# RMS statistics moved behind the first projection, broadcast on chip by matmul instead of through DRAM, and the token projections reordered

A Trainium2 kernel in Tile, reviewed for correctness before it was run.

## The reference

~~~python
import jax, jax.numpy as jnp
from jax import lax
import numpy as np
D_MODEL = 1024
BATCH = 1
SEQ = 1024
DEPTH = 1
SSM_WIDTH = D_MODEL // 2
SSM_GROUP = 16
SSM_GROUPS = SSM_WIDTH // SSM_GROUP
SSM_STATE = 64
NSA_HEADS = 8
NSA_KV_GROUPS = 2
HEADS_PER_GROUP = NSA_HEADS // NSA_KV_GROUPS
HEAD_DIM = 64
NSA_WIDTH = NSA_HEADS * HEAD_DIM
CMP_STRIDE = 16
CMP_BLOCK = 2 * CMP_STRIDE
CMP_HIDDEN = 2 * HEAD_DIM
SEL_BLOCK = 64
SEL_TOP_K = 16
WINDOW = 512
Q_BLOCK = 128
D_FF = 4 * D_MODEL
N_MIXERS = 2
KV_WIDTH = 3 * 2 * NSA_KV_GROUPS * HEAD_DIM
IN_WIDTH = SSM_WIDTH + NSA_WIDTH + KV_WIDTH + 3 * NSA_HEADS + N_MIXERS * D_MODEL
EPS = 1e-6
NEG_INF = -1e30
FORCE_BONUS = 1e4
kernel_name = "hybrid_s5_nsa_gated_block"
def rmsnorm(x, g):
    xf = x.astype(jnp.float32)
    y = xf * lax.rsqrt(jnp.mean(xf * xf, axis=-1, keepdims=True) + EPS)
    return (y * g.astype(jnp.float32)).astype(x.dtype)
def masked_softmax(s, mask):
    s = jnp.where(mask, s.astype(jnp.float32), NEG_INF)
    p = jax.nn.softmax(s, axis=-1)
    return jnp.where(mask, p, 0.0)
def alibi_slopes():
    h = jnp.arange(1, NSA_HEADS + 1, dtype=jnp.float32)
    return jnp.exp2(-8.0 * h / NSA_HEADS).reshape(NSA_KV_GROUPS, HEADS_PER_GROUP, 1, 1)
def s5_mixer(u, a_re, a_im, log_dt, b_re, b_im, c_re, c_im, d_skip, w_glu, b_glu):
    bsz, s, _ = u.shape
    f32 = jnp.float32
    ug = u.astype(f32).reshape(bsz, s, SSM_GROUPS, SSM_GROUP)
    ar = a_re.astype(f32)
    ai = a_im.astype(f32)
    dt = jnp.exp(log_dt.astype(f32))[:, None]
    mag = jnp.exp(ar * dt)
    abar_re = mag * jnp.cos(ai * dt)
    abar_im = mag * jnp.sin(ai * dt)
    den = ar * ar + ai * ai
    nr = abar_re - 1.0
    fr = (nr * ar + abar_im * ai) / den
    fi = (abar_im * ar - nr * ai) / den
    br = b_re.astype(f32)
    bi = b_im.astype(f32)
    bbar_re = fr[..., None] * br - fi[..., None] * bi
    bbar_im = fr[..., None] * bi + fi[..., None] * br
    bu_re = jnp.einsum('bsgc,gpc->bsgp', ug, bbar_re)
    bu_im = jnp.einsum('bsgc,gpc->bsgp', ug, bbar_im)
    a_seq_re = jnp.broadcast_to(abar_re, (1, s, SSM_GROUPS, SSM_STATE))
    a_seq_im = jnp.broadcast_to(abar_im, (1, s, SSM_GROUPS, SSM_STATE))
    def combine(left, right):
        a1r, a1i, b1r, b1i = left
        a2r, a2i, b2r, b2i = right
        return (a2r * a1r - a2i * a1i, a2r * a1i + a2i * a1r,
                a2r * b1r - a2i * b1i + b2r, a2r * b1i + a2i * b1r + b2i)
    _, _, xr, xi = lax.associative_scan(combine, (a_seq_re, a_seq_im, bu_re, bu_im), axis=1)
    y = (jnp.einsum('bsgp,gcp->bsgc', xr, c_re.astype(f32))
         - jnp.einsum('bsgp,gcp->bsgc', xi, c_im.astype(f32))
         + d_skip.astype(f32).reshape(SSM_GROUPS, SSM_GROUP) * ug).reshape(bsz, s, SSM_WIDTH)
    yg = jax.nn.gelu(y)
    out = yg * jax.nn.sigmoid(yg @ w_glu.astype(f32) + b_glu.astype(f32))
    return out.astype(u.dtype)
def compress_blocks(tok, pe, w1, w2):
    bsz, g, s, d = tok.shape
    chunks = tok.reshape(bsz, g, s // CMP_STRIDE, CMP_STRIDE, d)
    blocks = jnp.concatenate([chunks[:, :, :-1], chunks[:, :, 1:]], axis=3) + pe
    flat = blocks.reshape(bsz, g, s // CMP_STRIDE - 1, CMP_BLOCK * d)
    return jax.nn.gelu(flat @ w1) @ w2
def nsa_mixer(q, kv, gate_logits, cmp_pe_k, cmp_pe_v, cmp_wk1, cmp_wk2, cmp_wv1, cmp_wv2,
              q_norm_g, k_norm_g):
    bsz, s, _ = q.shape
    G, HG, d = NSA_KV_GROUPS, HEADS_PER_GROUP, HEAD_DIM
    f32 = jnp.float32
    q = rmsnorm(q.reshape(bsz, s, G, HG, d), q_norm_g).transpose(0, 2, 3, 1, 4)
    kv = kv.reshape(bsz, s, 3, 2, G, d).transpose(2, 3, 0, 4, 1, 5)
    kc = rmsnorm(compress_blocks(kv[0, 0], cmp_pe_k, cmp_wk1, cmp_wk2), k_norm_g[0])
    vc = compress_blocks(kv[0, 1], cmp_pe_v, cmp_wv1, cmp_wv2)
    n_cmp = kc.shape[2]
    n_sel = s // SEL_BLOCK
    k_top = min(SEL_TOP_K, n_sel)
    ks = rmsnorm(kv[1, 0], k_norm_g[1]).reshape(bsz, G, n_sel, SEL_BLOCK, d)
    vs = kv[1, 1].reshape(bsz, G, n_sel, SEL_BLOCK, d)
    pad = ((0, 0), (0, 0), (WINDOW, 0), (0, 0))
    kw = jnp.pad(rmsnorm(kv[2, 0], k_norm_g[2]), pad)
    vw = jnp.pad(kv[2, 1], pad)
    gates = jax.nn.sigmoid(gate_logits.reshape(bsz, s, 3, G, HG).astype(f32))
    gates = gates.astype(q.dtype).transpose(0, 3, 4, 1, 2)
    slopes = alibi_slopes()
    scale = HEAD_DIM ** -0.5
    c_end = (jnp.arange(n_cmp) * CMP_STRIDE + CMP_BLOCK - 1).astype(f32)
    blk_ids = jnp.arange(n_sel)
    bi = jnp.arange(bsz)[:, None, None, None]
    gi = jnp.arange(G)[None, :, None, None]
    sel_off = jnp.arange(SEL_BLOCK)
    win_off = jnp.arange(Q_BLOCK + WINDOW)
    def query_block(i):
        qs = i * Q_BLOCK
        qb = lax.dynamic_slice_in_dim(q, qs, Q_BLOCK, axis=3)
        gb = lax.dynamic_slice_in_dim(gates, qs, Q_BLOCK, axis=3)
        t = qs + jnp.arange(Q_BLOCK)
        tf = t.astype(f32)
        dist_c = tf[:, None] - c_end[None, :]
        sc = jnp.einsum('bghqd,bgcd->bghqc', qb, kc).astype(f32) * scale - slopes * dist_c
        pc = masked_softmax(sc, dist_c >= 0)
        o_cmp = jnp.einsum('bghqc,bgcd->bghqd', pc.astype(vc.dtype), vc)
        imp = jnp.pad(pc.sum(axis=2), ((0, 0), (0, 0), (0, 0), (0, 1)))
        chunks = imp.reshape(bsz, G, Q_BLOCK, n_sel, SEL_BLOCK // CMP_STRIDE)
        prev = jnp.pad(chunks[..., :-1, -1], ((0, 0), (0, 0), (0, 0), (1, 0)))
        imp_sel = chunks.sum(axis=-1) + prev
        cur = t // SEL_BLOCK
        valid = blk_ids[None, :] <= cur[:, None]
        forced = ((blk_ids[None, :] == 0) | (blk_ids[None, :] == cur[:, None])
                  | (blk_ids[None, :] == cur[:, None] - 1))
        imp_sel = jnp.where(valid, imp_sel + jnp.where(forced, FORCE_BONUS, 0.0), NEG_INF)
        _, idx = lax.top_k(imp_sel, k_top)
        k_g = ks[bi, gi, idx].reshape(bsz, G, Q_BLOCK, k_top * SEL_BLOCK, d)
        v_g = vs[bi, gi, idx].reshape(bsz, G, Q_BLOCK, k_top * SEL_BLOCK, d)
        pos = (idx[..., None] * SEL_BLOCK + sel_off).reshape(bsz, G, Q_BLOCK, k_top * SEL_BLOCK)
        dist_s = (t[None, None, :, None] - pos).astype(f32)[:, :, None]
        ss = jnp.einsum('bghqd,bgqkd->bghqk', qb, k_g).astype(f32) * scale - slopes * dist_s
        ps = masked_softmax(ss, dist_s >= 0)
        o_slc = jnp.einsum('bghqk,bgqkd->bghqd', ps.astype(v_g.dtype), v_g)
        kwb = lax.dynamic_slice_in_dim(kw, qs, Q_BLOCK + WINDOW, axis=2)
        vwb = lax.dynamic_slice_in_dim(vw, qs, Q_BLOCK + WINDOW, axis=2)
        s_pos = qs - WINDOW + win_off
        dist_w = t[:, None] - s_pos[None, :]
        mask_w = (dist_w >= 0) & (dist_w < WINDOW) & (s_pos[None, :] >= 0)
        sw = jnp.einsum('bghqd,bgkd->bghqk', qb, kwb).astype(f32) * scale - slopes * dist_w.astype(f32)
        pw = masked_softmax(sw, mask_w)
        o_win = jnp.einsum('bghqk,bgkd->bghqd', pw.astype(vwb.dtype), vwb)
        return gb[..., 0:1] * o_cmp + gb[..., 1:2] * o_slc + gb[..., 2:3] * o_win
    out = lax.map(query_block, jnp.arange(s // Q_BLOCK))
    return out.transpose(1, 0, 4, 2, 3, 5).reshape(bsz, s, NSA_WIDTH)
def setup_inputs(seed: int = 0) -> dict:
    key = jax.random.key(seed)
    ks = jax.random.split(key, 32)
    L = DEPTH
    f32 = jnp.float32
    def nrm(k, shape, scale):
        return jax.random.normal(k, shape, f32) * scale
    return {
        'x': nrm(ks[0], (BATCH, SEQ, D_MODEL), 1.0),
        'norm1_g': 1.0 + nrm(ks[1], (L, D_MODEL), 0.02),
        'w_in': nrm(ks[2], (L, D_MODEL, IN_WIDTH), D_MODEL ** -0.5),
        'ssm_a_re': -0.5 + nrm(ks[3], (L, SSM_GROUPS, SSM_STATE), 0.01),
        'ssm_a_im': np.pi * jnp.arange(SSM_STATE, dtype=f32) + nrm(ks[4], (L, SSM_GROUPS, SSM_STATE), 0.01),
        'ssm_log_dt': jax.random.uniform(ks[5], (L, SSM_GROUPS), f32, np.log(1e-3), np.log(1e-1)),
        'ssm_b_re': nrm(ks[6], (L, SSM_GROUPS, SSM_STATE, SSM_GROUP), (2 * SSM_GROUP) ** -0.5),
        'ssm_b_im': nrm(ks[7], (L, SSM_GROUPS, SSM_STATE, SSM_GROUP), (2 * SSM_GROUP) ** -0.5),
        'ssm_c_re': nrm(ks[8], (L, SSM_GROUPS, SSM_GROUP, SSM_STATE), SSM_STATE ** -0.5),
        'ssm_c_im': nrm(ks[9], (L, SSM_GROUPS, SSM_GROUP, SSM_STATE), SSM_STATE ** -0.5),
        'ssm_d': nrm(ks[10], (L, SSM_WIDTH), 1.0),
        'ssm_w_glu': nrm(ks[11], (L, SSM_WIDTH, SSM_WIDTH), SSM_WIDTH ** -0.5),
        'ssm_b_glu': nrm(ks[12], (L, SSM_WIDTH), 0.01),
        'cmp_pe_k': nrm(ks[13], (L, CMP_BLOCK, HEAD_DIM), 0.1),
        'cmp_pe_v': nrm(ks[14], (L, CMP_BLOCK, HEAD_DIM), 0.1),
        'cmp_wk1': nrm(ks[15], (L, CMP_BLOCK * HEAD_DIM, CMP_HIDDEN), (CMP_BLOCK * HEAD_DIM) ** -0.5),
        'cmp_wk2': nrm(ks[16], (L, CMP_HIDDEN, HEAD_DIM), CMP_HIDDEN ** -0.5),
        'cmp_wv1': nrm(ks[17], (L, CMP_BLOCK * HEAD_DIM, CMP_HIDDEN), (CMP_BLOCK * HEAD_DIM) ** -0.5),
        'cmp_wv2': nrm(ks[18], (L, CMP_HIDDEN, HEAD_DIM), CMP_HIDDEN ** -0.5),
        'q_norm_g': 1.0 + nrm(ks[19], (L, HEAD_DIM), 0.02),
        'k_norm_g': 1.0 + nrm(ks[20], (L, 3, HEAD_DIM), 0.02),
        'w_proj_ssm': nrm(ks[21], (L, SSM_WIDTH, D_MODEL), SSM_WIDTH ** -0.5),
        'w_proj_nsa': nrm(ks[22], (L, NSA_WIDTH, D_MODEL), NSA_WIDTH ** -0.5),
        'w_out': nrm(ks[23], (L, D_MODEL, D_MODEL), D_MODEL ** -0.5),
        'norm2_g': 1.0 + nrm(ks[24], (L, D_MODEL), 0.02),
        'w_up': nrm(ks[25], (L, D_MODEL, D_FF), D_MODEL ** -0.5),
        'w_down': nrm(ks[26], (L, D_FF, D_MODEL), D_FF ** -0.5),
    }
def reference(x, norm1_g, w_in, ssm_a_re, ssm_a_im, ssm_log_dt, ssm_b_re, ssm_b_im, ssm_c_re, ssm_c_im,
              ssm_d, ssm_w_glu, ssm_b_glu, cmp_pe_k, cmp_pe_v, cmp_wk1, cmp_wk2, cmp_wv1, cmp_wv2,
              q_norm_g, k_norm_g, w_proj_ssm, w_proj_nsa, w_out, norm2_g, w_up, w_down):
    bsz, s, _ = x.shape
    o1 = SSM_WIDTH
    o2 = o1 + NSA_WIDTH
    o3 = o2 + KV_WIDTH
    o4 = o3 + 3 * NSA_HEADS
    for l in range(DEPTH):
        h = rmsnorm(x, norm1_g[l])
        hp = h @ w_in[l]
        y_ssm = s5_mixer(hp[..., :o1], ssm_a_re[l], ssm_a_im[l], ssm_log_dt[l], ssm_b_re[l], ssm_b_im[l],
                         ssm_c_re[l], ssm_c_im[l], ssm_d[l], ssm_w_glu[l], ssm_b_glu[l])
        y_nsa = nsa_mixer(hp[..., o1:o2], hp[..., o2:o3], hp[..., o3:o4], cmp_pe_k[l], cmp_pe_v[l],
                          cmp_wk1[l], cmp_wk2[l], cmp_wv1[l], cmp_wv2[l], q_norm_g[l], k_norm_g[l])
        gate = jax.nn.sigmoid(hp[..., o4:].reshape(bsz, s, N_MIXERS, D_MODEL))
        merged = gate[..., 0, :] * (y_ssm @ w_proj_ssm[l]) + gate[..., 1, :] * (y_nsa @ w_proj_nsa[l])
        x = x + merged @ w_out[l]
        h2 = rmsnorm(x, norm2_g[l])
        x = x + jnp.square(jax.nn.relu(h2 @ w_up[l])) @ w_down[l]
    return x
_drawn_inputs = setup_inputs
def setup_inputs(seed=0):
    import zlib
    import numpy as np
    out = dict(_drawn_inputs(seed))
    spreads = {}
    factors = {'norm1_g': 7.113,
     'ssm_a_re': 64.0,
     'ssm_a_im': 2.967,
     'ssm_log_dt': 3.092,
     'ssm_b_re': 15.166,
     'ssm_b_im': 14.762,
     'ssm_c_re': 14.832,
     'ssm_c_im': 15.044,
     'ssm_b_glu': 64.0,
     'cmp_pe_k': 8.0,
     'cmp_pe_v': 8.559,
     'q_norm_g': 8.0,
     'k_norm_g': 8.0,
     'norm2_g': 8.594}
    for name, (base, spread) in spreads.items():
        noise = np.random.default_rng([zlib.crc32(name.encode()), seed]).standard_normal(out[name].shape)
        drawn = base * np.exp(spread * noise) if base else spread * noise
        out[name] = __import__('jax').numpy.asarray(drawn.astype(out[name].dtype))
    for name, factor in factors.items():
        out[name] = (out[name] * factor).astype(out[name].dtype)
    return out
~~~

## The kernel before

This version passed the check below.

Parts that the change does not touch are left out, as marked.

~~~python
from contextlib import ExitStack
import numpy as np
import concourse.bass as bass
import concourse.tile as tile
from concourse import mybir
from concourse._compat import with_exitstack
F32 = mybir.dt.float32
F32R = mybir.dt.float32r
I32 = mybir.dt.int32
AF = mybir.ActivationFunctionType
ALU = mybir.AluOpType
AX = mybir.AxisListType
PSUM = bass.MemoryType.PSUM
DRAM = bass.MemoryType.DRAM
EPS = 1e-6
NEG = -1e30
MAGIC = 12582912.0
GC = 0.7978845608028654
TWO_PI = 6.283185307179586
CH = 1.2734375
BC = ("u2b", "u3b", "hps", "cps", "ctp", "kp", "ip", "yp", "ktp", "qp", "op", "wT2", "wT3", "wB22", "dnc")
NH = 8
NBC = dict(b=2, c=2)
PERIOD = 6
FILL = 0.55
PB = 9
CY = 4
ATT = dict(op=("o", 1), b=("p", 3), c=("p", 3))
LAG = 2
QSTEP = 4
NP0 = 2
SLOPES = [2.0 ** -(h + 1) for h in range(8)]
@with_exitstack
def hybrid_block(ctx: ExitStack, tc: tile.TileContext, A, out):
    nc = tc.nc
    PE, ACT, DVE, POOL, SP = nc.tensor, nc.scalar, nc.vector, nc.gpsimd, nc.sync
    def pool(name, es=ctx, bufs=1, **kw):
        if kw.get("space") is None:
            kw["reuse_waits"] = "tile"
        return es.enter_context(tc.tile_pool(name=name, bufs=bufs, **kw))
    const = pool("const")
    dram = pool("dram", space=DRAM)
    psS = pool("psS", bufs=2, space=PSUM)
    pses = [ExitStack()]
# ... lines 45 to 51 left out
    def S_tile(name, shape=(128, 1024)):
        return psS.tile(list(shape), F32, tag="S", name=name)
    def B_tile(name, shape=(128, 512)):
        tag = "c" if name in BC else "b"
        tag, n = tags[0].get(name, tags[0].get(tag, (tag, NBC[tag])))
        return psB[0].tile(list(shape), F32, tag=tag, bufs=n, name=name)
    def load(p, name, shape, tag=None):
        t = p.tile(list(shape), F32, name="c_" + name, tag=tag or "c_" + name)
        SP.dma_start(out=t, in_=A[name])
        return t
    def mm3(o, lh, ll, rh, rl, first, last):
        PE.matmul(out=o, lhsT=lh, rhs=rh, start=first, stop=False)
        PE.matmul(out=o, lhsT=lh, rhs=rl, start=False, stop=False)
        PE.matmul(out=o, lhsT=ll, rhs=rh, start=False, stop=last)
    def tt(e, o, a, b, op):
        e.tensor_tensor(out=o, in0=a, in1=b, op=op)
# ... lines 68 to 84 left out
    def rsqrt(p, dst, a, tag):
        sh = list(a.shape)
        i = p.tile(sh, I32, name=tag + "i")
        t = p.tile(sh, F32, name=tag + "t")
# ... lines 89 to 91 left out
        for it in range(3):
            mul(DVE, t, y, y)
            stt(t, t, -0.5, a, ALU.mult, ALU.mult)
            stt(dst if it == 2 else y, t, 1.5, y, ALU.add, ALU.mult)
    g1 = load(const, "g1", (128, 8))
    warm = const.tile([128, 1], F32, name="warm")
    DVE.memset(warm, 0.0)
# ... lines 99 to 101 left out
    cB = pool("cB", caes, side="right")
    cA = pool("cA", caas, side="right")
    rstd = cA.tile([128, 8], F32, name="rstd")
    rbc = cB.tile([128, 1024], F32, name="rbc")
    gates = cA.tile([128, 8, 24], F32, name="gates")
    class Weights:
        def __init__(self, p, size, nr, nh):
            self.p, self.size, self.nr, self.nh = p, size, nr, nh
        def get(self, name, src, lo_eng=None, parts=1):
            n = int(np.prod(src.shape[1:]))
            raw = self.p.tile([128, self.size], F32, tag="wr", bufs=self.nr, name=name + "r")
            h = self.p.tile([128, self.size], F32R, tag="wh", bufs=self.nh, name=name + "h")
            l = self.p.tile([128, self.size], F32R, tag="wl", bufs=self.nh, name=name + "l")
# ... lines 115 to 118 left out
            if len(src.shape) == 3:
                return tuple(t[:, :n].rearrange("p (a b) -> p a b", a=src.shape[1]) for t in (h, l))
            return h[:, :n], l[:, :n]
    uD = dram.tile([4, 8, 16, 8, 128], F32, name="uD")
    yD = dram.tile([4, 8, 16, 8, 128], F32, name="yD")
    cD = dram.tile([2, 128, 1024], F32, name="cD")
    oD = dram.tile([4, 128, 1024], F32, name="oD")
    xD = dram.tile([8, 128, 1024], F32, name="xD")
    sD = dram.tile([2, 1024], F32, name="sD")
    hD = dram.tile([32, 128, 1024], F32, name="hD")
    pD = dram.tile([8, 128, 1024], F32, name="pD")
    gD = dram.tile([16, 128, 1024], F32, name="gD")
    rD = dram.tile([1024], F32, name="rD")
    rsD = dram.tile([8, 128], F32, name="rsD")
    rbD = dram.tile([8, 16, 128], F32, name="rbD")
    rU = cA.tile([128, 128], F32, name="rU")
    wes = ExitStack()
    W = Weights(pool("w", wes), 536, 2, NH)
    qkvD = dram.tile([2, 8, 128, 512], F32, name="qkvD")
    p1 = ExitStack()
    hp = pool("hT", p1)
    hTh = [hp.tile([128, 1024], F32R, name=f"hTh{k}") for k in range(8)]
    hTl = [hp.tile([128, 1024], F32R, name=f"hTl{k}") for k in range(8)]
    xp = pool("xs", p1, bufs=2)
    ms6 = [cA.tile([128, 8, 6], F32, name=f"ms6{g}") for g in range(2)]
    kch, kcl = (cA.tile([128, 2, 64], F32R, name=n) for n in ("kch", "kcl"))
    Vc = cA.tile([128, 2, 2, 64], F32R, name="Vc")
    def xtile(name):
        return xp.tile([128, 1024], F32, tag="xs", name=name)
    s5es = ExitStack()
    cp = pool("cmp", s5es)
    sp = pool("s5p", s5es)
    s5 = pool("s5", s5es, bufs=2)
    ups = [S_tile("u0"), S_tile("u1")]
    ups += [(B_tile(f"u{m}a"), B_tile(f"u{m}b")) for m in (2, 3)]
    def ubank(m, half):
        return ups[m][:, half * 512:(half + 1) * 512] if m < 2 else ups[m][half][:, :]
    HALVES = [slice(0, 512), slice(512, 1024)]
    ss = cA.tile([128, 8], F32, name="ss")
    ss2 = cA.tile([128, 2, 8], F32, name="ss2")
    for k in range(8):
        xs = xtile("xs")
        if k:
            wh, wl = W.get("wu", A["wu"][k], DVE)
        for sl in HALVES if k == 0 else [slice(0, 1024)]:
            tc.keep_in_program_order(SP.dma_start(out=xs[:, sl], in_=A["xT"][k * 128:(k + 1) * 128, sl]))
            split_scaled(hTh[k][:, sl], hTl[k][:, sl], xs[:, sl], g1[:, k:k + 1])
            if k + sl.start == 0:
                wh, wl = W.get("wu", A["wu"][k], DVE, NP0)
        for half, m in ([(h, m) for h in range(2) for m in (2, 3, 0, 1)] if k == 0 else [(h, m) for m in (2, 3, 0, 1) for h in range(2)]):
                ms = slice(m * 128, (m + 1) * 128)
                mm3(ubank(m, half), wh[:, ms], wl[:, ms],
                    hTh[k][:, HALVES[half]], hTl[k][:, HALVES[half]], k == 0, k == 7)
        if k == 7:
            break
        for t in ((0, 1) if k == 0 else (k + 1,)):
            for hf, sl in enumerate(HALVES):
                xt = s5.tile([128, 512], F32, tag=("Ct", "St")[hf], name="xt")
                SP.dma_start(out=xt, in_=A["x"][t * 128:(t + 1) * 128, sl])
                act(xt, xt, AF.Square, accum_out=ss2[:, hf, t:t + 1])
    with tc.high_priority():
        tt(DVE, ss, ss2[:, 0], ss2[:, 1], ALU.add)
        ts(DVE, ss, ss, 1.0 / 1024, ALU.mult, EPS, ALU.add)
        rsqrt(cA, rstd, ss[:], "r1")
        SP.dma_start(out=rD[:].rearrange("(t p) -> p t", p=128), in_=rstd, allow_slow_non_contiguous=True)
        SP.dma_start(out=rbc, in_=rD[:].partition_broadcast(128))
        SP.dma_start(out=rsD[:], in_=rD[:].rearrange("(k s) -> s k", s=8), allow_slow_non_contiguous=True)
        SP.dma_start(out=rbD[:], in_=rsD[:].unsqueeze(1).to_broadcast([8, 16, 128]))
        SP.dma_start(out=rU, in_=rbD[:].rearrange("s c k -> (s c) k"))
    ident = load(cA, "ident", (128, 128))
    ar = load(sp, "a_re", (128, 32))
    ai = load(sp, "a_im", (128, 32))
    ldt = load(sp, "log_dt", (128, 32))
    B1 = load(sp, "b1", (128, 32, 16))
    B2 = load(sp, "b2", (128, 32, 16))
    C1 = load(sp, "c1", (128, 32, 16))
    C2 = load(sp, "c2", (128, 32, 16))
    sgn = load(sp, "sgn", (128, 2))
    eD = load(sp, "dsk", (16, 32, 16))
    kidx = load(sp, "kidx", (128, 128))
    hpi = sp.tile([128, 1], F32, name="hpi")
    DVE.memset(hpi, TWO_PI / 4)
    mul(POOL, eD, eD, ident[0:16, None, 0:16].to_broadcast([16, 32, 16]))
    ts(POOL, C1, C1, sgn[:, 0:1], ALU.mult, 1.0, ALU.mult)
    ts(POOL, C2, C2, -1.0, ALU.mult, 1.0, ALU.mult)
    ts(POOL, B2, B2, sgn[:, 1:2], ALU.mult, 1.0, ALU.mult)
    def sm(name):
        return sp.tile([128, 32], F32, name=name)
# ... lines 207 to 211 left out
    e_i = sp.tile([128, 32], I32, name="e_i")
# ... lines 213 to 257 left out
    Pr = sp.tile([128, 9, 32], F32, name="Pr")
    Pi = sp.tile([128, 9, 32], F32, name="Pi")
    Gr = sp.tile([128, 8, 32], F32, name="Gr")
    Gi = sp.tile([128, 8, 32], F32, name="Gi")
    cx1 = s5.tile([128, 8, 32], F32, tag="p1", bufs=1, name="cx1")
    cx2 = s5.tile([128, 8, 32], F32, tag="p2", bufs=1, name="cx2")
# ... lines 264 to 278 left out
    for a, n in ((1, 1), (2, 2), (4, 4)):
        bb = lambda P: P[:, a:a + 1, :].to_broadcast([128, n, 32])
        cmul(Pr[:, a + 1:a + 1 + n, :], Pi[:, a + 1:a + 1 + n, :], Pr[:, 1:1 + n, :], Pi[:, 1:1 + n, :], bb(Pr), bb(Pi), n)
    fr, fi, den = sm("fr"), sm("fi"), sm("den")
# ... lines 283 to 289 left out
    tt(DVE, fr, fr, e_p, ALU.add)
    mul(DVE, fr, fr, den)
    mul(DVE, fi, ai_, ar)
    mul(DVE, e_p, nr, ai)
    tt(DVE, fi, fi, e_p, ALU.subtract)
    mul(DVE, fi, fi, den)
    for s in range(8):
        POOL.tensor_copy(out=Gr[:, s, :], in_=Pr[:, 7 - s, :])
        POOL.tensor_copy(out=Gi[:, s, :], in_=Pi[:, 7 - s, :])
    Fr, Fi = sp.tile([128, 8, 32], F32, name="Fr"), sp.tile([128, 8, 32], F32, name="Fi")
    cmul(Fr, Fi, Gr, Gi, fr[:, None, :].to_broadcast([128, 8, 32]), fi[:, None, :].to_broadcast([128, 8, 32]), 8)
    Gr, Gi = Fr, Fi
    for m in (2, 3, 0, 1):
        uT = xp.tile([128, 8, 128], F32, tag="xs", name="uT")
        for half in range(2):
            src = ubank(m, half).rearrange("p (k s) -> p s k", s=8)
            dst = uT[:, :, half * 64:(half + 1) * 64]
            if half == 0:
                act(dst, src)
            else:
                DVE.tensor_copy(out=dst, in_=src)
        SP.dma_start(out=uD[m].rearrange("s c g k -> (c g) s k"), in_=uT)
    gl = cA.tile([128, 8, 24], F32, name="gl")
    def wblock(name):
        return [W.get(name, A[name][j]) for j in range(4)]
    def proj_tok(ws, g, c0):
        n = 268 if g == 0 else 256
        na, j0 = (4, 0) if c0 == 0 else (2, 4)
        for t in range(8):
            ps = B_tile("pj")
            o = ps[:, :n]
            sl = slice(t * 128, (t + 1) * 128)
            for k in range(8):
                h, l = ws[k // 2]
                PE.matmul(out=o, lhsT=hTh[k][:, sl], rhs=h[:, k % 2, :], start=k == 0, stop=False)
                PE.matmul(out=o, lhsT=hTl[k][:, sl], rhs=h[:, k % 2, :], start=False, stop=False)
                PE.matmul(out=o, lhsT=hTh[k][:, sl], rhs=l[:, k % 2, :], start=False, stop=k == 7)
            rw = xp.tile([128, 256], F32, tag="rw", bufs=4, name="rw")
            act(rw, ps[:, 0:256], scale=rstd[:, t:t + 1])
            SP.dma_start(out=qkvD[g, t, :, c0:c0 + 256], in_=rw)
            if g == 0:
                j = 0 if c0 == 0 else 12
                ts(DVE, gl[:, t, j:j + 12], ps[:, 256:268], rstd[:, t:t + 1], ALU.mult)
            sq = xp.tile([128, 4, 64], F32, tag="sq", bufs=2, name="sq")
            act(sq[:, 0:na, :], rw[:, 0:na * 64].rearrange("p (a d) -> p a d", a=na), AF.Square)
            DVE.tensor_reduce(out=ms6[g][:, t, j0:j0 + na], in_=sq[:, 0:na, :], axis=AX.X, op=ALU.add)
            yield 1
    def proj_gate(ws):
        for m in range(16):
            w, ws = ws, gate_weights(m + 1) if m < 15 else None
            if m == 14:
                wlast.append(wblock("wq1"))
            for half, sl in enumerate(HALVES):
                ps = B_tile("gt")
                for k in range(8):
                    h, l = w[k // 4]
                    mm3(ps, h[:, k % 4, :], l[:, k % 4, :], hTh[k][:, sl], hTl[k][:, sl], k == 0, k == 7)
                gt = xp.tile([128, 512], F32, tag="gt", bufs=2, name="gt")
                mul(DVE, gt, ps, rbc[:, sl])
                SP.dma_start(out=gD[m][:, sl], in_=gt)
                yield 1
    def gate_weights(m):
        return [W.get("wm", A["wm"][m][:, 4 * i:4 * i + 4, :]) for i in range(2)]
    def proj_cmp(ws):
        for j in range(2):
            ps = S_tile("ck")
            js = slice(j * 128, (j + 1) * 128)
            for half in range(2):
                for k in range(8):
                    h, l = ws[k // 2]
                    mm3(ps[:, HALVES[half]], h[:, k % 2, js], l[:, k % 2, js],
                        hTh[k][:, HALVES[half]], hTl[k][:, HALVES[half]], k == 0, k == 7)
                yield 2
            cT = xtile("cT")
            mul(DVE, cT, ps, rbc)
            SP.dma_start(out=cD[j], in_=cT)
            stored.append(j)
            if j == 0:
                active.insert(0, cmp_all())
    def cmp_stage(j, nm):
        w1 = [xtile("w1")[:].rearrange("p (a b) -> p a b", a=8) for _ in range(2)]
        for hf in range(2):
            SP.dma_start(out=w1[hf], in_=A["w1" + nm][:, 8 * hf:8 * hf + 8, :])
        w2 = load(cp, "w2" + nm, (128, 64), tag="w2")
        pe = load(cp, "pe" + nm, (128, 16), tag="pe")
        ct = cp.tile([128, 2, 1024], F32, tag="ct", name="ct")
        src = cD[j].rearrange("(g d) t -> d g t", g=2)
# ... lines 377 to 380 left out
        cv = ct[:].rearrange("p g (n i a) -> p g n i a", i=8, a=2)[:, :, :, :, 0]
        hps = B_tile("hps", (128, 2, 64))
        for i in range(16):
            if i % 8 == 0:
                for g in range(2):
                    tt(DVE, cv[:, g], cv[:, g], pe[:, None, i:i + 8].to_broadcast([128, 64, 8]), ALU.add)
            if i == 0:
                tt(DVE, pe[:, 8:16], pe[:, 8:16], pe[:, 0:8], ALU.subtract)
            PE.matmul(out=hps[:, :, 0:63], lhsT=w1[i // 8][:, i % 8, :], rhs=ct[:, :, 2 * i:2 * i + 993:16], start=i == 0, stop=i == 15)
        y = cp.tile([128, 2, 63], F32, name="cy")
        w = cp.tile([128, 2, 63], F32, name="cw")
        hid = cp.tile([128, 2, 64], F32, name="hid")
# ... lines 393 to 403 left out
        yield
        cps_ = B_tile("cps", (64, 2, 64))
        for g in range(2):
            PE.matmul(out=cps_[:, g, :], lhsT=hid[:, g, :], rhs=w2, start=True, stop=True)
        if nm == "v":
            act(Vc[0:64, :, 0, :], cps_)
            tt(DVE, Vc[0:64, :, 1, :], cps_, Vc[0:64, :, 0, :].bitcast(F32), ALU.subtract)
            act(Vc[64:128], Vc[0:64].bitcast(F32))
            return
        kc = cp.tile([64, 2, 64], F32, name="kc")
        kd = cp.tile([64, 2, 2, 64], F32, name="ckd")
        kq = kd[:, :, 0, :]
        kr = cp.tile([64, 2], F32, name="kr")
        act(kc, cps_)
        yield
        mul(DVE, kq, kc, kc)
        DVE.tensor_reduce(out=kr, in_=kq, axis=AX.X, op=ALU.add)
        ts(DVE, kr, kr, 1.0 / 64, ALU.mult, EPS, ALU.add)
        rsqrt(cp, kr, kr[:], "ckr")
        mul(DVE, kd, kc[:, :, None, :].to_broadcast([64, 2, 2, 64]), kr[:, :, None, None].to_broadcast([64, 2, 2, 64]))
        yield
        yield
        tp = B_tile("ctp", (128, 2, 64))
        for g in range(2):
            PE.transpose(out=tp[:, g, :], in_=kd[:, g].rearrange("p a d -> p (a d)"), identity=ident[0:64, 0:64])
        split_scaled(kch, kcl, tp, gk[:, 0:1])
    NB = 4
    def s5_batch(gb):
        gs = slice(gb * NB, gb * NB + NB)
        CW = NB * 128
        def st(tag, name, n=CW, bufs=2):
            return s5.tile([128, n], F32, tag=tag, name=name, bufs=bufs)
# ... lines 436 to 439 left out
        def pw(P, a, n):
            return P[:, a:a + n, gs].rearrange("p t g -> p g t")[:, :, :, None].to_broadcast([128, NB, n, 16])
        def cc(M, n):
            return M[:, gs, None, :].to_broadcast([128, NB, n, 16])
        def gg(g):
            return slice(g * 128, (g + 1) * 128)
        Ct, St = st("Ct", "Ct"), st("St", "St")
        q1, q2 = st("p1", "q1", bufs=1), st("p2", "q2", bufs=1)
        kb = kidx[:, None, :].to_broadcast([128, NB, 128])
        mul(DVE, v3(q1), kb, fh[:, gs, None].to_broadcast([128, NB, 128]))
        mul(POOL, v3(Ct), kb, fl[:, gs, None].to_broadcast([128, NB, 128]))
        ts(DVE, q2, q1, MAGIC, ALU.add, MAGIC, ALU.subtract)
        tt(DVE, q1, q1, q2, ALU.subtract)
        tt(DVE, q1, q1, Ct, ALU.add)
        ts(DVE, q2, q1, MAGIC, ALU.add, MAGIC, ALU.subtract)
        tt(DVE, q1, q1, q2, ALU.subtract)
        yield
        act(q2, q1, AF.Abs)
        act(St, q1, AF.Sin, scale=6.283185)
        act(Ct, q2, AF.Sin, scale=-TWO_PI, bias=hpi)
        AB, O1 = st("AB", "AB", bufs=3), st("O1", "O1", NB * 144)
        t1 = st("p3", "p3b", NB * 144, bufs=1)
# ... lines 462 to 471 left out
        yield
        mul(POOL, v3(Uc), v3(Uc), rU[:, None, :].to_broadcast([128, NB, 128]))
        T = st("T", "T")
        kp = B_tile("kp", (16, NB, 128))
# ... lines 476 to 480 left out
        kz = s5.tile([16, NB, 256], F32, tag="kz", bufs=1, name="kz")
# ... lines 482 to 490 left out
        for g in range(NB):
            PE.matmul(out=xx[:, gg(g)], lhsT=I1[:, gg(g)], rhs=Uc[:, gg(g)], start=True, stop=True)
        z, zz = st("AB", "z", bufs=3), st("zz", "zz")
        mul(DVE, z, xx, Ct)
        mul(DVE, zz[0:64], xx[64:128], St[64:128])
        stt(zz[64:128], xx[0:64], -1.0, St[0:64], ALU.mult, ALU.mult)
        tt(DVE, z, z, zz, ALU.add)
        for g in range(NB):
            DVE.tensor_tensor_scan(out=zz[:, gg(g)], data0=m8[:, gb * NB + g:gb * NB + g + 1].to_broadcast([128, 128]),
                                   data1=z[:, gg(g)], initial=0.0, op0=ALU.mult, op1=ALU.add)
        yield
        a, b = st("I1", "sa"), st("I2", "sb", bufs=1)
        POOL.memset(v3(a)[:, :, 0:1], 0.0)
        av, bv, zv = v3(a)[:, :, 1:128], v3(b)[:, :, 1:128], v3(zz)[:, :, 0:127]
        mul(DVE, av, v3(Ct)[:, :, 0:127], zv)
        mul(POOL, bv[64:128], zv[0:64], v3(St)[0:64, :, 0:127])
        stt(bv[0:64], zv[64:128], -1.0, v3(St)[64:128, :, 0:127], ALU.mult, ALU.mult)
        yield
        tt(DVE, av, av, bv, ALU.add)
        yield
        yp = B_tile("yp")
        for g in range(NB):
            PE.matmul(out=yp[:, gg(g)], lhsT=T[:, gg(g)], rhs=Uc[:, gg(g)], start=True, stop=False)
            PE.matmul(out=yp[:, gg(g)], lhsT=O1[:, g * 144 + 16:g * 144 + 144], rhs=a[:, gg(g)], start=False, stop=True)
        y, w = st("AB", "y", bufs=3), st("zz", "w")
        act(w, yp, AF.Square)
        act(y, yp)
        ts(POOL, w, w, 0.044715, ALU.mult, 1.0, ALU.add)
# ... lines 519 to 526 left out
    def prep(g, K):
        kvp = kvps[g]
        def rows(hf):
            r = ac.tile([128, 4, 256], F32, tag="rk", name="rk")
# ... lines 531 to 533 left out
        kh = [kvp.tile([128, 1024], F32R, name=f"kh{b}") for b in range(2)]
        kl = [kvp.tile([128, 1024], F32R, name=f"kl{b}") for b in range(2)]
        vs = [kvp.tile([128, 8, 2, 64], F32R, name=f"vs{b}") for b in range(2)]
# ... lines 537 to 541 left out
        for hf in range(2):
            if hf:
                r = rows(hf)
                yield
            hs, sl = slice(4 * hf, 4 * hf + 4), HALVES[hf]
            for b in range(2):
                kd = ac.tile([128, 4, 2, 64], F32, tag="kd", bufs=1, name="kd")
                mul(DVE, kd, r[:, :, b * 64:b * 64 + 64][:, :, None, :].to_broadcast([128, 4, 2, 64]),
                    rs6[:, hs, 4 + b:5 + b][:, :, :, None].to_broadcast([128, 4, 2, 64]))
                yield
                tps = B_tile("ktp", (128, 4, 128))
                for tq in range(4):
                    PE.transpose(out=tps[:, tq, :], in_=kd[:, tq].rearrange("p a d -> p (a d)"), identity=ident)
                split_scaled(kh[b][:, sl], kl[b][:, sl], tps[:].rearrange("p a b -> p (a b)"), gk[:, b + 1:b + 2])
                src = r[:, :, 128 + b * 64:192 + b * 64]
                act(vs[b][:, hs, 0, :], src)
                tt(POOL, vs[b][:, hs, 1, :], src, vs[b][:, hs, 0, :].bitcast(F32), ALU.subtract)
                yield
    gk = load(cA, "gk", (128, 3))
    hsc = load(cA, "hsc", (128, 2, 6))
    class Parts:
        def __init__(self, t):
# ... lines 564 to 569 left out
    def scales(g, p, tp):
        rs6s[g] = p.tile([128, 8, 6], F32, name=f"rs6{g}")
        mm, rr = (tp.tile([128, 8, 6], F32, name=n) for n in ("m6", "rr6"))
        ts(DVE, mm, ms6[g], 1.0 / 64, ALU.mult, EPS, ALU.add)
        rsqrt(tp, rr, mm[:], "r6")
        mul(DVE, rs6s[g], rr, hsc[:, g:g + 1, :].to_broadcast([128, 8, 6]))
    def cmp_all():
        yield from cmp_stage(0, "k")
# ... lines 578 to 584 left out
    def bg(steps=1):
        for _ in range(steps):
            period[0] += 1
            if period[0] >= PERIOD and nbatch[0] < 32 // NB:
                active.append(s5_batch(nbatch[0]))
                nbatch[0] += 1
                period[0] -= PERIOD
            for a in list(active):
                if next(a, 0) == 0:
                    active.remove(a)
    for _ in range(3):
        next(active[0])
    wa = wblock("wkv0")
    for nm, g, c0 in (("wc", 0, 256), ("wq0", None, None), ("wkv1", 0, 0), ("wm", 1, 256)):
        wn = None
        for st in proj_cmp(wa) if g is None else proj_tok(wa, g, c0):
            wn = wn or (wblock(nm) if nm != "wm" else gate_weights(0))
            bg(st)
        wa = wn
        if (g, c0) == (0, 0):
            act(gl, gl, AF.Tanh, scale=0.5)
            ts(DVE, gates, gl, 0.5, ALU.mult, 0.5, ALU.add)
            scales(0, cA, Parts(xtile("sc")))
    wlast = []
    for st in proj_gate(wa):
        bg(st)
    wa = wlast.pop()
    class Ring:
        def __init__(self, pw, p, nraw, npc):
            self.pw, self.p, self.nraw, self.npc = pw, p, nraw, npc
        def raw(self, src):
            t = self.p.tile([128, 512], F32, tag="raw", bufs=self.nraw, name="raw")
            SP.dma_start(out=t, in_=src)
            return t
        def piece(self, t):
            l = self.pw.tile([128, 512], F32R, tag="wl", bufs=self.npc, name="wl")
            h = self.pw.tile([128, 512], F32R, tag="wh", bufs=self.npc, name="wh")
# ... lines 622 to 627 left out
        def comb(self, x, y, op):
            t = self.p.tile([128, 512], F32, tag="sum", bufs=2, name="sum")
# ... lines 630 to 636 left out
    def glu_fill():
        hbg = glp.tile([128, 4], F32, name="hbg")
# ... lines 639 to 641 left out
        def rows(p, name, n):
            return ([p.tile([128, 512], F32R, tag=name + "h", bufs=n, name=name + "h") for _ in range(n)],
                    [p.tile([128, 512], F32R, tag=name + "l", bufs=n, name=name + "l") for _ in range(n)])
        def g_tile(name):
            return glp.tile([128, 512], F32, tag="t", bufs=2, name=name)
# ... lines 647 to 653 left out
        for hf, sl in enumerate(HALVES):
# ... lines 655 to 663 left out
            for m in range(4):
# ... lines 665 to 668 left out
                sg, yf = g_tile("sg"), glp.tile([128, 512], F32, tag="yf", name="yf")
# ... lines 670 to 674 left out
            for m in range(8):
# ... lines 676 to 684 left out
                yield
    last = proj_tok(wa, 1, 0)
    while active:
        bg()
# ... lines 689 to 693 left out
    ac = pool("attc", at, side="right")
    cb = load(ac, "cbias", (128, 1024))
    wb = load(ac, "wbias", (128, 640))
    mb = load(ac, "mbias", (128, 120))
    cval = load(ac, "cval", (128, 1))
    gq = load(ac, "gq", (128, 1))
    glp = pool("glu", at, side="right")
    kvps[0] = pool("kv0", at, side="right")
# ... lines 702 to 704 left out
    def fill_early():
        if early[0]:
            early[0] -= 1
            next(fill)
    def scores(ps, q, kh, kl, c0, w):
        parts = [(0, w)] if w <= 512 else [(0, w // 2), (512, w // 2)]
        for p, (o, n) in enumerate(parts):
# ... lines 712 to 719 left out
    def unit_scores(g, i, K):
        rs6, kh, kl = rs6s[g], K["kh"], K["kl"]
        qd = ac.tile([128, 4, 2, 64], F32, tag="qd", bufs=1, name="qd")
# ... lines 723 to 727 left out
        qT = ac.tile([128, 4, 128], F32R, tag="qT", bufs=2, name="qT")
# ... lines 729 to 733 left out
        sums = pp.tile([128, 3, 4], F32, tag="sums", bufs=3, name="sums")
        mx = pp.tile([128, 3, 4], F32, tag="mx", bufs=3, name="mx")
        rs = pp.tile([128, 3, 4], F32, tag="rs", bufs=3, name="rs")
        pts = []
        st = dict(g=g, i=i, K=K, w=w, ww=ww, sums=sums, pts=pts)
        for h in range(4):
            yield st
            nsl = -SLOPES[g * 4 + h]
            pS = pp.tile([128, 1024], F32, tag="pS", bufs=PB, name="pS")
            pW = pp.tile([128, 704], F32, tag="pW", bufs=PB, name="pW")
# ... lines 744 to 767 left out
    def unit_values(st):
# ... lines 769 to 781 left out
        for n, (which, c0, kn, v) in enumerate(jobs):
# ... lines 783 to 786 left out
            ph = pp.tile([128, 4, 128], F32R, tag="ph", bufs=3, name="ph")
            pl = pp.tile([128, 4, 128], F32R, tag="pl", bufs=3, name="pl") if kn == 128 else ph[64:128]
# ... lines 789 to 795 left out
        ot = pp.tile([128, 2, 128], F32, tag="ot", bufs=2, name="ot")
# ... lines 797 to 825 left out
    def load_q(n):
        g, i = order[n]
        rqs[order[n]] = ac.tile([128, 256], F32, tag="rq", bufs=3, name="rq")
# ... lines 829 to 877 left out
    def op_tile(name):
        return big.tile([128, 512], F32R, tag="B", bufs=40, name=name)
    def wd_tile(name):
        return big.tile([128, 512], F32R, tag="W", bufs=16, name=name)
# ... lines 882 to 887 left out
    def T_tile(name):
        return tmp.tile([128, 1024], F32, tag="t", bufs=3, name=name)
    NRM = "T1"
    class Winograd:
        NAMES = ["B11", "T2", "B21", "T3", "T1", "B22", "T4"]
# ... lines 893 to 926 left out
        def first(self, ws):
# ... lines 928 to 931 left out
            return ps
        def run(self, w0, w1, r0, r1, ahead={}, first=None):
            pc = self.pieces(w0, w1, first is None)
            c11, c12, c21, c22 = r0[:, 0:512], r0[:, 512:1024], r1[:, 0:512], r1[:, 512:1024]
# ... lines 936 to 955 left out
    PAIRS = [0, 4, 1, 5, 2, 6, 3, 7]
# ... lines 957 to 965 left out
    for m0 in (0, 4):
        ws = []
        for hf in (1, 0):
            sl = HALVES[hf]
            for m in range(m0, m0 + 4):
                if hf:
                    ws.append(ring.blocks(wpn.pop(0) if wpn else ring.raw(A["wpn"][m])))
                pa = t1p.tile([128, 512], F32, tag="pa", bufs=4, name="pa")
                SP.dma_start(out=pa, in_=pD[m][:, sl])
                gb = t1p.tile([128, 512], F32, tag="gb", bufs=4, name="gb")
# ... lines 976 to 985 left out
    X2 = {m: x2p.tile([128, 1024], F32, name=f"x2{m}") for m in PAIRS}
    H2 = Winograd()
    sq = x2p.tile([128, 1024], F32, name="sq")
    ones = x2p.tile([128, 128], F32, name="ones")
    POOL.memset(ones, 1.0)
    g2 = load(x2p, "g2", (128, 8))
    NG = 16
    H2.alloc(3)
    for n, m in enumerate(PAIRS):
# ... lines 995 to 1003 left out
        for hf in (1, 0):
# ... lines 1005 to 1009 left out
            else:
                x2q = x2p.tile([128, 512], F32, tag="T", bufs=2, name="x2q")
# ... lines 1012 to 1035 left out
    def u_tiles(name):
        return T_tile(name), mlp.tile([128, 1024], F32, tag="u", bufs=3, name=name)
# ... lines 1038 to 1052 left out
    class Group:
        def __init__(self, js):
            self.js, self.h, self.l, self.x = js, {}, {}, [None] * 4
        def weights(self):
            self.w = [[None] * 4 for _ in self.js]
            for i, c, dh in ((0, 0, 0), (1, 0, 1), (3, 1, 0), (2, 1, 1)):
                for k, f in enumerate(self.js):
                    self.w[k][i] = wd_tile("wd").bitcast(F32)
                    SP.dma_start(out=self.w[k][i], in_=A["wdn"][(f + c * NG) * 128:(f + c * NG + 1) * 128, HALVES[dh]])
        def load(self, k):
            f = self.js[k]
            if k < 3:
# ... lines 1065 to 1095 left out
    ORDER = ["B11", "T2", "T3", "T1", "B21", "B22", "T4"]
# ... lines 1097 to 1107 left out
    with tc.high_priority():
        n2 = mlp.tile([128, 8], F32, name="n2")
# ... lines 1110 to 1113 left out
        rs2 = mlp.tile([128, 1024], F32, name="rs2")
        SP.dma_start(out=rs2, in_=sD[1].partition_broadcast(128))
    relu2(0, r)
    for j in range(1, NG - 1):
        up(j)
        if j == 6:
            acc = {}
            for q, mo, hf in (("11", 0, 0), ("22", 4, 1), ("3", 0, 1), ("4", 4, 0)):
                acc[q] = [mlp.tile([128, 1024], F32, name=f"acc{q}{i}") for i in range(2)]
# ... lines 1123 to 1134 left out
    TO = dict(B11=["11", "22"], T2=["22"], B21=["11"], T3=["3", "22"], T1=["4", "22"], B22=["3"], T4=["4"])
    for p in range(7 * len(groups)):
        g, n = groups[p // 7], ORDER[p % 7]
        ahead(p + 3)
        if p % 2:
            ps = [B_tile(x) for x in ("dnb", "dnc", "dnb", "dnc")]
        else:
            ts_ = [S_tile("dn") for _ in range(2)]
            ps = [t[:, sl] for t in ts_ for sl in HALVES] + ts_
        last = g is groups[-1]
        pcs = [g.piece(n, k) for k in range(4)]
# ... lines 1146 to 1149 left out
        if last and n in ("B21", "B22", "T4"):
            a = acc[TO[n][0]]
            mo, hf = {"B21": (0, 0), "B22": (0, 1), "T4": (4, 0)}[n]
            for m in range(4):
                if m % 2 == 0:
                    o = T_tile("o")
                ov, av = o[:, HALVES[m % 2]], a[m // 2][:, HALVES[m % 2]]
                tt(DVE, ov, av, ps[m], ALU.add if n == "B21" else ALU.subtract)
                store(mo + m, hf, ov)
            continue
        for q in TO[n]:
            a = acc[q]
            if p % 2:
                units = [(a[m // 2][:, HALVES[m % 2]], ps[m]) for m in range(4)]
            else:
                units = [(a[i], ps[4 + i]) for i in range(2)]
            for x, y in units:
                tt(DVE, x, y, x, ALU.add)
        if last and n == "T1":
            for m in range(4):
                store(4 + m, 1, acc["22"][m // 2][:, HALVES[m % 2]])
            for q in "34":
                for i in range(2):
                    tt(DVE, acc[q][i], acc["22"][i], acc[q][i], ALU.subtract)
    mles.close()
def layouts(inp):
    f = {k: np.asarray(v) for k, v in inp.items()}
    x = f["x"][0]
    w = f["w_in"][0]
# ... lines 1179 to 1182 left out
    def kblocks(cols, per):
        n = cols.shape[1]
        return cols.reshape(8 // per, per, 128, n).transpose(0, 2, 1, 3)
    perm = np.arange(512).reshape(4, 8, 16).transpose(0, 2, 1).reshape(512)
    r["wu"] = w[:, 0:512][:, perm].reshape(8, 128, 512)
    def kv(b, v, g):
# ... lines 1189 to 1191 left out
    for g in range(2):
        q = w[:, 512 + g * 256:768 + g * 256]
        kvg = np.concatenate([kv(1, 0, g), kv(2, 0, g), kv(1, 1, g), kv(2, 1, g)], axis=1)
        if g == 0:
            q = np.concatenate([q, gcol[:, :12]], axis=1)
            kvg = np.concatenate([kvg, gcol[:, 12:]], axis=1)
        r[f"wq{g}"] = kblocks(q, 2)
        r[f"wkv{g}"] = kblocks(kvg, 2)
    r["wc"] = kblocks(w[:, 1024:1280], 2)
    def dup(a):
        a = a.T
        return np.concatenate([a, a], axis=0)
    r["a_re"] = dup(f["ssm_a_re"][0])
    r["a_im"] = dup(f["ssm_a_im"][0])
    r["log_dt"] = np.broadcast_to(f["ssm_log_dt"][0], (128, 32))
    br, bi = (f[n][0].transpose(1, 0, 2) for n in ("ssm_b_re", "ssm_b_im"))
    cr, ci = (f[n][0].transpose(2, 0, 1) for n in ("ssm_c_re", "ssm_c_im"))
    cat = lambda a, b: np.concatenate([a, b], axis=0)
    r["b1"], r["b2"], r["c1"], r["c2"] = cat(br, bi), cat(bi, br), cat(cr, ci), cat(ci, cr)
    r["dsk"] = np.broadcast_to(f["ssm_d"][0].reshape(32, 16), (16, 32, 16))
    f32 = np.float32
    sg = np.ones((128, 2), f32)
    sg[64:, 0] = -1
    sg[:64, 1] = -1
    r["sgn"] = sg
    r["kidx"] = np.broadcast_to(np.arange(128, dtype=f32), (128, 128))
    r["gq"] = np.concatenate([f["q_norm_g"][0]] * 2)[:, None]
    r["gk"] = np.concatenate([f["k_norm_g"][0].T] * 2, axis=0)
    for c in "kv":
        r["w1" + c] = f[f"cmp_w{c}1"][0].reshape(16, 128, 128).transpose(1, 0, 2)
        r["w2" + c] = f[f"cmp_w{c}2"][0]
        r["pe" + c] = f[f"cmp_pe_{c}"][0].reshape(16, 128).T
    p = np.arange(128)[:, None]
    d = p + 896 - np.arange(1024)[None]
    r["cbias"] = np.where(d >= 0, -d, NEG).astype(f32)
    d = p + 512 - np.arange(640)[None]
    r["wbias"] = np.where((d >= 0) & (d < 512), -d, NEG).astype(f32)
    d = p + 865 - 16 * np.arange(120)[None]
    r["mbias"] = np.where(d >= 0, -d, NEG).astype(f32)
    r["cval"] = (p >= 31).astype(f32)
    hs = np.ones((2, 6), f32)
    for h in range(8):
        hs[h // 4, h % 4] = 0.125 / SLOPES[h]
    r["hsc"] = np.broadcast_to(hs, (128, 2, 6))
    r["bglu"] = f["ssm_b_glu"][0][perm].reshape(4, 128).T
    def mblocks(a):
        nk, nm = a.shape[0] // 128, a.shape[1] // 128
        return a.reshape(nk, 128, nm, 128).transpose(2, 1, 0, 3)
    r["wglu"] = mblocks(f["ssm_w_glu"][0][perm][:, perm])
    r["wps"], r["wpn"] = mblocks(f["w_proj_ssm"][0][perm]), mblocks(f["w_proj_nsa"][0])
    r["wm"] = mblocks(w[:, 1816:])
    r["wo"] = mblocks(f["w_out"][0])
    r["wup"] = mblocks(f["w_up"][0])
    r["wdn"] = f["w_down"][0]
    r["g2"] = f["norm2_g"][0].reshape(8, 128).T
    r["ident"] = np.eye(128, dtype=f32)
    return {k: np.ascontiguousarray(v) for k, v in r.items()}
def kernel(**inputs):
    import concourse.bacc as _bacc
    from concourse.bass_utils import run_bass_kernel_spmd as _run
    arrays = layouts(inputs)
    nc = _bacc.Bacc("TRN2", target_bir_lowering=False, num_devices=1)
    A = {}
    feed = {}
    for name, a in arrays.items():
        feed[f"in_{name}"] = a
        A[name] = nc.dram_tensor(f"in_{name}", a.shape, mybir.dt.from_np(a.dtype), kind="ExternalInput").ap()
    out = nc.dram_tensor("out_0", (1024, 1024), F32, kind="ExternalOutput").ap()
    with tile.TileContext(nc, schedule_with_timeline_sim=True) as tc:
        hybrid_block(tc, A, out)
    r = _run(nc, [feed], core_ids=[0])
    return np.ascontiguousarray(np.asarray(r.results[0]["out_0"]).T)[None]
~~~

## The change

The change takes the row statistics of `x` out of the first matmul loop and computes `rstd` while the SSM constants are prepared. It replaces the chain of small DRAM transfers (`rD`, `rsD`, `rbD`) with four identity matmuls per half, which put `rstd` along the free axis of every partition in `rbc`. A masked multiply and a reduction then turn `rbc` into the chunked layout `rU`. The compression projection now runs first, so that the PE has work that needs `rstd` only at its evacuation.

~~~diff
--- before.py
+++ after.py
@@ -127,11 +127,8 @@
     sD = dram.tile([2, 1024], F32, name="sD")
     hD = dram.tile([32, 128, 1024], F32, name="hD")
     pD = dram.tile([8, 128, 1024], F32, name="pD")
     gD = dram.tile([16, 128, 1024], F32, name="gD")
-    rD = dram.tile([1024], F32, name="rD")
-    rsD = dram.tile([8, 128], F32, name="rsD")
-    rbD = dram.tile([8, 16, 128], F32, name="rbD")
     rU = cA.tile([128, 128], F32, name="rU")
     wes = ExitStack()
     W = Weights(pool("w", wes), 536, 2, NH)
     qkvD = dram.tile([2, 8, 128, 512], F32, name="qkvD")
@@ -168,25 +165,10 @@
         for half, m in ([(h, m) for h in range(2) for m in (2, 3, 0, 1)] if k == 0 else [(h, m) for m in (2, 3, 0, 1) for h in range(2)]):
                 ms = slice(m * 128, (m + 1) * 128)
                 mm3(ubank(m, half), wh[:, ms], wl[:, ms],
                     hTh[k][:, HALVES[half]], hTl[k][:, HALVES[half]], k == 0, k == 7)
-        if k == 7:
-            break
-        for t in ((0, 1) if k == 0 else (k + 1,)):
-            for hf, sl in enumerate(HALVES):
-                xt = s5.tile([128, 512], F32, tag=("Ct", "St")[hf], name="xt")
-                SP.dma_start(out=xt, in_=A["x"][t * 128:(t + 1) * 128, sl])
-                act(xt, xt, AF.Square, accum_out=ss2[:, hf, t:t + 1])
-    with tc.high_priority():
-        tt(DVE, ss, ss2[:, 0], ss2[:, 1], ALU.add)
-        ts(DVE, ss, ss, 1.0 / 1024, ALU.mult, EPS, ALU.add)
-        rsqrt(cA, rstd, ss[:], "r1")
-        SP.dma_start(out=rD[:].rearrange("(t p) -> p t", p=128), in_=rstd, allow_slow_non_contiguous=True)
-        SP.dma_start(out=rbc, in_=rD[:].partition_broadcast(128))
-        SP.dma_start(out=rsD[:], in_=rD[:].rearrange("(k s) -> s k", s=8), allow_slow_non_contiguous=True)
-        SP.dma_start(out=rbD[:], in_=rsD[:].unsqueeze(1).to_broadcast([8, 16, 128]))
-        SP.dma_start(out=rU, in_=rbD[:].rearrange("s c k -> (s c) k"))
     ident = load(cA, "ident", (128, 128))
+    smask = load(cA, "smask", (128, 8))
     ar = load(sp, "a_re", (128, 32))
     ai = load(sp, "a_im", (128, 32))
     ldt = load(sp, "log_dt", (128, 32))
     B1 = load(sp, "b1", (128, 32, 16))
@@ -298,8 +280,19 @@
         POOL.tensor_copy(out=Gi[:, s, :], in_=Pi[:, 7 - s, :])
     Fr, Fi = sp.tile([128, 8, 32], F32, name="Fr"), sp.tile([128, 8, 32], F32, name="Fi")
     cmul(Fr, Fi, Gr, Gi, fr[:, None, :].to_broadcast([128, 8, 32]), fi[:, None, :].to_broadcast([128, 8, 32]), 8)
     Gr, Gi = Fr, Fi
+    def wblock(name):
+        return [W.get(name, A[name][j]) for j in range(4)]
+    wa = wblock("wc")
+    for t in range(8):
+        for hf, sl in enumerate(HALVES):
+            xt = s5.tile([128, 512], F32, tag=("T", "zz")[hf], name="xt")
+            SP.dma_start(out=xt, in_=A["x"][t * 128:(t + 1) * 128, sl])
+            act(xt, xt, AF.Square, accum_out=ss2[:, hf, t:t + 1])
+    tt(DVE, ss, ss2[:, 0], ss2[:, 1], ALU.add)
+    ts(DVE, ss, ss, 1.0 / 1024, ALU.mult, EPS, ALU.add)
+    rsqrt(cA, rstd, ss[:], "r1")
     for m in (2, 3, 0, 1):
         uT = xp.tile([128, 8, 128], F32, tag="xs", name="uT")
         for half in range(2):
             src = ubank(m, half).rearrange("p (k s) -> p s k", s=8)
@@ -309,10 +302,18 @@
             else:
                 DVE.tensor_copy(out=dst, in_=src)
         SP.dma_start(out=uD[m].rearrange("s c g k -> (c g) s k"), in_=uT)
     gl = cA.tile([128, 8, 24], F32, name="gl")
-    def wblock(name):
-        return [W.get(name, A[name][j]) for j in range(4)]
+    def spread():
+        for hf, sl in enumerate(HALVES):
+            ps = B_tile("pj")
+            for t in range(4):
+                PE.matmul(out=ps[:, t * 128:(t + 1) * 128], lhsT=rstd[:, 4 * hf + t:4 * hf + t + 1].to_broadcast([128, 128]), rhs=ident,
+                          start=True, stop=True)
+            act(rbc[:, sl], ps)
+        rs = xp.tile([128, 128, 8], F32, tag="xs", name="rs")
+        mul(DVE, rs, rbc[:].rearrange("p (k s) -> p k s", s=8), smask[:, None, :].to_broadcast([128, 128, 8]))
+        DVE.tensor_reduce(out=rU, in_=rs, axis=AX.X, op=ALU.add)
     def proj_tok(ws, g, c0):
         n = 268 if g == 0 else 256
         na, j0 = (4, 0) if c0 == 0 else (2, 4)
         for t in range(8):
@@ -359,8 +360,10 @@
                     h, l = ws[k // 2]
                     mm3(ps[:, HALVES[half]], h[:, k % 2, js], l[:, k % 2, js],
                         hTh[k][:, HALVES[half]], hTl[k][:, HALVES[half]], k == 0, k == 7)
                 yield 2
+            if j == 0:
+                spread()
             cT = xtile("cT")
             mul(DVE, cT, ps, rbc)
             SP.dma_start(out=cD[j], in_=cT)
             stored.append(j)
@@ -593,10 +596,9 @@
                 if next(a, 0) == 0:
                     active.remove(a)
     for _ in range(3):
         next(active[0])
-    wa = wblock("wkv0")
-    for nm, g, c0 in (("wc", 0, 256), ("wq0", None, None), ("wkv1", 0, 0), ("wm", 1, 256)):
+    for nm, g, c0 in (("wkv0", None, None), ("wq0", 0, 256), ("wkv1", 0, 0), ("wm", 1, 256)):
         wn = None
         for st in proj_cmp(wa) if g is None else proj_tok(wa, g, c0):
             wn = wn or (wblock(nm) if nm != "wm" else gate_weights(0))
             bg(st)
@@ -1244,8 +1246,9 @@
     r["wup"] = mblocks(f["w_up"][0])
     r["wdn"] = f["w_down"][0]
     r["g2"] = f["norm2_g"][0].reshape(8, 128).T
     r["ident"] = np.eye(128, dtype=f32)
+    r["smask"] = np.repeat(np.eye(8, dtype=f32), 16, axis=0)
     return {k: np.ascontiguousarray(v) for k, v in r.items()}
 def kernel(**inputs):
     import concourse.bacc as _bacc
     from concourse.bass_utils import run_bass_kernel_spmd as _run
~~~

## The check

The check is the build for the chip, then a run in the instruction-level simulator with its race detector on. The run must end, and the outputs must be finite and agree with the reference within bounds. The ways it can end:

A. it passes
B. a data race: two accesses to the same memory (SBUF, PSUM or DRAM) that nothing orders, a PSUM bank conflict among them
C. a semaphore race: a wait that different increments can meet, or an increment or clear that is not ordered with a wait and can change what the wait sees
D. deadlock or hang: instructions wait on each other for ever, whether the build finds the cycle, the simulator stops, or the run times out
E. NaN or inf turns up in an output or on the way
F. wrong values: finite, but they differ from the reference by more than the check allows
G. a read of memory that was never written or still holds another tile's data, or an access out of bounds
H. the build refuses the kernel: no space, an operand or instruction that the hardware rules do not allow, or a check of the builder such as low-precision accumulation
I. the chip stops the program with an error

## The review, before the run

**Order of `rU`: written in `spread()`, read in `s5_batch`.** This is the riskiest place. The old code wrote `rU` by DMA before any batch was traced. Now its only writer is `DVE.tensor_reduce(out=rU, in_=rs, ...)` inside `spread()`, called from `proj_cmp` under `if j == 0:` after both halves have yielded. Its reader is `mul(POOL, v3(Uc), v3(Uc), rU[:, None, :]...)`. Tile derives dependencies from trace order, so the writer must be traced first.

Generator steps before `spread()`:
- `for _ in range(3): next(active[0])` gives 3. `active[0]` must be batch 0, since `cmp_all` is inserted only later.
- Half 0 of `j == 0` does `yield 2`, and the loop body calls `bg(2)`, which gives 2.
- Half 1 does the same, which gives 2.

Batch 0 has therefore been resumed 7 times when `spread()` is first traced. The multiply stays behind the writer only if at least 7 yields come before it. Two are visible: one after the `q1` range reduction and one directly before the multiply. The other five would have to sit in the 14 lines left out (436–439 and 462–471). Those lines must also define `v3`, allocate and load `Uc`, and build `AB` and `O1`. One or two yields there are likely, five are not.

With 2 to 4 yields in total, the multiply is traced in the initial three resumes or in the first `bg(2)`. It then reads a tile that has no earlier write. Tile gives a slot at the first write, so there is neither a producer to wait for nor data. If it does build, the multiply reads bytes that nobody has written. The later reduction only becomes a write after that read.

**`rbc`.** It is written by `act(rbc[:, sl], ps)` in `spread()`, before `mul(DVE, cT, ps, rbc)` for `j == 0` and before `proj_gate`. Safe.

**`rstd`.** It is computed before the projections, so `proj_tok` and `spread()` see a writer. Safe.

**Broadcast arithmetic.** `lhsT` is column t of `rstd` repeated 128 times and `rhs=ident`, so out[m, n] = rstd[n, t], which is token t*128+n. Correct. The operands are fp32. The zero-step stationary operand is a small build risk.

**PSUM in `spread()`.** Four `start=True, stop=True` groups share one bank. The Trainium skill's "PSUM — Partial Sum Buffer" page says the first-matmul flag clears status bits and not data, and nothing accumulates here. `xx` already uses this pattern. `pj` takes tag "b", whose `u2a` and `u3a` are drained first.

**`smask` and `rU` layout.** `np.repeat(np.eye(8), 16, axis=0)` selects s = p//16. The reduction gives rbc[p, 8k + p//16], equal to the old `(s c) k` layout. The shapes (128,128,8) and (128,128) agree.

**`xs` ring, two slots.** `rs` has 1024 floats, the size of the tag. The order is four `uT`, `rs`, `cT`, then the two `w1` tiles. The `cT`/`w1` interplay for `j == 1` is the one that passed before.

**`xt` tiles.** They moved to tags "T" and "zz", both 512 wide with 2 buffers. All 16 loads precede the batches' use of these tags. Safe.

**Weights.** `wblock("wc")` feeds `proj_cmp`, then `wkv0`→(0,256), `wq0`→(0,0) and `wkv1`→(1,256). Each block pairs with its call. Four live plus four ahead fits `NH = 8`. `gl` is complete before its tanh at (0,0).

**SBUF space.** `smask` adds 32 bytes of data per partition before padding. A small risk.

The least trusted place is the position of `spread()` relative to batch 0's multiply by `rU`. The passing case needs an unlikely number of unseen yields.

Chances: A 9%, B 1%, C 1%, D 6%, E 14%, F 3%, G 57%, H 8%, I 1%.

Forecast: G

## The result

The version read memory that it had not written, or went out of bounds.

~~~text
RuntimeError: Attempt to read data for sbuf tensor rU_89 (id: 11) accessed memory that's uninitialized
~~~

## The repair

A later version passed the same check. Against the failing version:

~~~diff
--- before.py
+++ after.py
@@ -354,21 +354,22 @@
     def proj_cmp(ws):
         for j in range(2):
             ps = S_tile("ck")
             js = slice(j * 128, (j + 1) * 128)
             for half in range(2):
                 for k in range(8):
                     h, l = ws[k // 2]
                     mm3(ps[:, HALVES[half]], h[:, k % 2, js], l[:, k % 2, js],
                         hTh[k][:, HALVES[half]], hTl[k][:, HALVES[half]], k == 0, k == 7)
-                yield 2
+                yield 2 * j
             if j == 0:
                 spread()
+                yield 4
             cT = xtile("cT")
             mul(DVE, cT, ps, rbc)
             SP.dma_start(out=cD[j], in_=cT)
             stored.append(j)
             if j == 0:
                 active.insert(0, cmp_all())
     def cmp_stage(j, nm):
         w1 = [xtile("w1")[:].rearrange("p (a b) -> p a b", a=8) for _ in range(2)]
         for hf in range(2):
~~~

## Why

The fault is the order in which Python traces the only write of `rU` and its first read.

In the earlier version, `SP.dma_start(out=rU, ...)` sat right after the first matmul loop, before any SSM batch was traced. The change moves the write to `DVE.tensor_reduce(out=rU, in_=rs, axis=AX.X, op=ALU.add)` inside `spread()`. That function runs only when `proj_cmp` reaches `if j == 0:`. The visible reader is the batch's `mul(POOL, v3(Uc), v3(Uc), rU[:, None, :]...)`.

Count batch 0's resumes before `spread()`, taking `active[0]` to be that batch (its creation is in lines left out):
- `for _ in range(3): next(active[0])` gives three.
- For `j == 0`, each of the two halves ends in `yield 2`. The caller runs `bg(st)`, so each half gives two more.

That makes seven resumes. If the multiply stands after y yields, it is traced in resume y + 1. With y at most 6 it is traced before `spread()`. Tile takes its dependencies from the order of the code, so the multiply had no producer to wait for, and the later reduction could only be ordered after that read. The read met bytes nobody had written, hence `sbuf tensor rU_89 (id: 11) accessed memory that's uninitialized`.

The repair works through two lines that belong together. `yield 2 * j` yields 0 for `j == 0`, so `bg(0)` advances nothing and batch 0 has still had only its three initial resumes when `spread()` is traced. The added `yield 4` then gives back the four background steps after the write. For `j == 1`, `2 * j` is still 2. The number of background steps is therefore unchanged, and the four steps of `j == 0` move to after both halves' matmuls and `spread()`.

The zero yields still do one job. The caller's `wn = wn or (wblock(nm) ...)` runs on the first of them, so the next weights are still requested early.

This cures the fault and does not merely silence the check: the multiply is now traced after the reduction, and Tile orders the two. No initial value was written into `rU` to satisfy the checker.

The repair also bounds the unseen code. The multiply cannot lie within the first three resumes, or the repaired version would read `rU` unwritten too. The failure rules out 7 or more, so y is between 3 and 6. Which value it is, and whether the read fell in the first or the second `bg(2)`, is not settled.

The repair leaves the identity matmuls, `smask`, the masked reduction, the moved `xt` loads and the new projection order alone, and the check then passed. None of them caused this failure. The cure does depend on the count in `range(3)`: enough further early resumes would bring the fault back (not run).

## On a chip

It would do harm: nothing makes batch 0's multiply wait for the reduction, so it would scale `Uc` by whatever bytes lay in that SBUF slot and spoil that batch's SSM outputs. This rests on the code's order of read and write and was not run on a chip; what the bytes would hold is not shown.

## The review in hindsight

The forecast was right. The deciding step was the count "Batch 0 has therefore been resumed 7 times when `spread()` is first traced", set against the number of yields needed before the multiply. Turning generator steps into a trace order exposed the missing producer.

One part was looser than the rest. "With 2 to 4 yields in total" was a guess about lines left out. The failure and the repair together show 3 to 6, so the multiply was not traced in the initial three resumes, which the review had left open. The conclusion needed only fewer than seven yields, so it stood.

The items marked safe around it, namely the `rbc` arithmetic, `smask`, the `pj` bank, the `xs` ring and the weight pairing, were left unchanged by the repair, and that version passed.

## What to carry to other kernels

When a change moves a tile's only write into a function that runs later, list every reader and check that each is still traced after it. Where generators interleave the work, count the resumes before the write and the yields before the read, since Tile draws dependencies from the order of the code and does not by itself make a read wait for a write traced later. A repair can be as small as moving the background steps to after the write while keeping their total.
